# A change to a kernel

A Trainium2 kernel in Tile. Each change is traced through the code before it is run; then its result is given, and at the end why.

## The inputs

From the reference program:

~~~python
D_MODEL = 1024
BATCH = 1
SEQ = 2048
DEPTH = 1
CHUNK = 64
SUB_CHUNK = 16
N_SUB = CHUNK // SUB_CHUNK
N_MEM = 256
M_HEADS = 4
M_DK = 128
M_DV = 128
M_QK = M_HEADS * M_DK
M_WIDTH = M_HEADS * M_DV
CONV_W = 4
G_HEADS = 4
G_DK = 64
G_DV = 128
G_QK = G_HEADS * G_DK
G_WIDTH = G_HEADS * G_DV
G_RANK = 16
G_TAU = 16.0
MIX_WIDTH = M_WIDTH + G_WIDTH
X_HEADS = 4
X_DH = D_MODEL // X_HEADS
D_FF = 4 * D_MODEL
ALPHA = (2.0 * DEPTH) ** 0.25
BETA = (8.0 * DEPTH) ** -0.25
LN_EPS = 1e-5
IN_SIZES = (M_QK, M_QK, M_WIDTH, M_WIDTH, M_HEADS, M_HEADS, G_QK, G_QK, G_WIDTH, G_WIDTH, G_RANK)
IN_COLS = sum(IN_SIZES)
IN_SPLITS = tuple(int(s) for s in np.cumsum(IN_SIZES)[:-1])
kernel_name = "hymba_mlstm_gla_deepnorm_memxattn"
_first_inputs = setup_inputs
_narrow_inputs = setup_inputs
~~~

The reference program's inputs, by name, type and shape:

~~~text
x: float32 [1, 2048, 1024]
mem: float32 [1, 256, 1024]
ln_in_g: float32 [1024]
ln_in_b: float32 [1024]
w_in: float32 [1, 1024, 3608]
conv_w: float32 [1, 4, 1024]
conv_b: float32 [1, 1024]
m_i_bias: float32 [1, 4]
m_f_bias: float32 [1, 4]
m_norm_g: float32 [1, 512]
g_lr_w: float32 [1, 16, 256]
g_lr_b: float32 [1, 256]
g_norm_g: float32 [1, 512]
w_out: float32 [1, 1024, 1024]
ln1_g: float32 [1, 1024]
ln1_b: float32 [1, 1024]
x_wq: float32 [1, 1024, 1024]
x_wk: float32 [1, 1024, 1024]
x_wv: float32 [1, 1024, 1024]
x_wo: float32 [1, 1024, 1024]
ln2_g: float32 [1, 1024]
ln2_b: float32 [1, 1024]
w_ff1: float32 [1, 1024, 4096]
w_ff2: float32 [1, 4096, 1024]
ln3_g: float32 [1, 1024]
ln3_b: float32 [1, 1024]
~~~

## The kernel

This version passes the check below. Parts that the changes do not touch are left out, as marked.

~~~python
from contextlib import ExitStack
import numpy as np
import concourse.bass as bass
from concourse import bass_isa, mybir
from concourse._compat import with_exitstack
from concourse.masks import make_identity
F32 = mybir.dt.float32
F16 = mybir.dt.float16
I32 = mybir.dt.int32
U8 = mybir.dt.uint8
AF = mybir.ActivationFunctionType
ALU = mybir.AluOpType
AX = mybir.AxisListType
P = 128
T = 2048
D = 1024
KC = D // P
NT = T // P
TB = 512
NB = T // TB
CPB = TB // P
NMEM = 256
DFF = 4096
FB = 256
NJ = DFF // FB
ALPHA = 2.0 ** 0.25
EPS = 1e-5
M_SCALE = float(128 ** -0.5)
LEVELS = (64, 32, 16, 8, 4, 2, 1)
EXP_FIELD = 0x7F800000
HEAD_BOUND = 11.5
QK_UP = 2.0 ** 25
PF0 = 2
PF = 1
MA = 0
XO = 1
GA = 2
# ... lines 38 to 44 stand in the diff
    out = np.zeros((P, len(LEVELS), 4, 64), np.float32)
    for i, m in enumerate(LEVELS):
        t = np.array([t for t in range(P) if (t // m) % 2 == 1])[None, :]
        ok = (s // (2 * m) == t // (2 * m)) & ((s // m) % 2 == 0)
        out[:, i] = np.where(ok, 1.0, 0.0)[:, None, :]
    return out.reshape(P, -1)
@with_exitstack
def layer_kernel(ctx: ExitStack, tc, a, out):
    nc = tc.nc
    PSUM = bass.MemoryType.PSUM
    const = ctx.enter_context(tc.tile_pool(name="const", bufs=1))
    sm = ctx.enter_context(tc.tile_pool(name="sm", bufs=3))
    wst = ctx.enter_context(tc.tile_pool(name="wst", bufs=1))
    wsp = ctx.enter_context(tc.tile_pool(name="wsp", bufs=4))
    big = ctx.enter_context(tc.tile_pool(name="big", bufs=4))
    ps = ctx.enter_context(tc.tile_pool(name="ps", bufs=1, space=PSUM))
    dram = ctx.enter_context(tc.tile_pool(name="dram", bufs=1, space=bass.MemoryType.DRAM))
    def ps_mm():
        return ps.tile([P, 512], F32, name="mm", bufs=2)
    def ps_s():
        return ps.tile([P, 512], F32, name="s", bufs=4)
    def ps_o():
        return ps.tile([P, 512], F32, name="o", bufs=2)
    def slab(shape, dt):
        return big.tile(shape, dt, name="slab")
    ident = const.tile([P, P], F32, name="ident")
    make_identity(nc, ident)
    mhalf = const.tile([P, 16], F32, name="mhalf")
    nc.vector.memset(mhalf, -0.5)
    h0_d = [dram.tile([P, D], F32, name=f"h0_d{i}") for i in range(NT)]
    ah2_d = [dram.tile([P, D], F32, name=f"ah2_d{i}") for i in range(NT)]
    y_d = [dram.tile([CPB, P, 8, 2, P], F16, name=f"y_d{b}") for b in range(NB)]
    h2_d = [dram.tile([P, 7, D], F16, name=f"h2_d{i}") for i in range(NT // 2)]
    w1_d = [dram.tile([4, P, 2048], F16, name=f"w1_d{j}") for j in range(NJ)]
    w2_d = [dram.tile([2, P, 2048], F16, name=f"w2_d{j}") for j in range(NJ)]
    nm_d = dram.tile([64, P], F32, name="nm_d")
    sc_d = dram.tile([64, P], F32, name="sc_d")
    glr_d = dram.tile([16, T], F32, name="glr_d")
    wqk_d = [dram.tile([2, P, 2048], F16, name=f"wqk_d{h}") for h in range(4)]
    vo_d = [dram.tile([2, P, 2048], F16, name=f"vo_d{h}") for h in range(4)]
    def pow2(mx, name, k=1, bufs=4, pool=None, bits=14):
        pool = pool or sm
        e = sm.tile([P, k], I32, name="p2e")
        n = sm.tile([P, k], I32, name="p2n")
        s = pool.tile([P, k], I32, name=f"{name}_s", bufs=bufs)
        v = pool.tile([P, k], I32, name=f"{name}_i", bufs=bufs)
        nc.vector.tensor_scalar(e, mx.bitcast(I32), EXP_FIELD, None, ALU.bitwise_and)
        nc.vector.tensor_scalar(n, e, float(64 << 23), -1.0, ALU.max, ALU.mult)
        nc.vector.tensor_scalar(s, n, float((254 + bits) << 23), None, ALU.add)
        nc.vector.tensor_scalar(v, e, float(64 << 23), float(bits << 23), ALU.max, ALU.subtract)
# ... lines 95 to 105 stand in the diff
        return stg
    def split_with(stg, s, hi, lo, pool=False):
        if pool:
            nc.scalar.activation(stg, stg, AF.Copy, scale=s)
            nc.scalar.copy(hi, stg)
            nc.gpsimd.tensor_tensor(lo, stg, hi, ALU.subtract)
        else:
            nc.scalar.activation(hi, stg, AF.Copy, scale=s)
            nc.vector.scalar_tensor_tensor(lo, stg, s, hi, ALU.mult, ALU.subtract)
    def w_pair(pool=None):
        pool = pool or wsp
        return pool.tile([P, 2048], F16, name="whi"), pool.tile([P, 2048], F16, name="wlo")
# ... lines 118 to 126 stand in the diff
            nc.vector.tensor_tensor(iv, v, inv_other, ALU.mult)
            v = iv
        return hi, lo, v
    def mm3(psum, pairs, start=True, stop=True):
        n = len(pairs)
        for i, (lh, ll, rh, rl) in enumerate(pairs):
            nc.tensor.matmul(psum, lhsT=lh, rhs=rh, start=(start and i == 0), stop=False)
            nc.tensor.matmul(psum, lhsT=lh, rhs=rl, start=False, stop=False)
            nc.tensor.matmul(psum, lhsT=ll, rhs=rh, start=False, stop=(stop and i == n - 1))
    def gb_load(pool, g, b, name):
        gt = pool.tile([P, D], F32, name=f"g_{name}")
        bt = pool.tile([P, D], F32, name=f"b_{name}")
        nc.sync.dma_start(gt, g.partition_broadcast(P))
        nc.sync.dma_start(bt, b.partition_broadcast(P))
        return gt, bt
    def ln_scale(gt, bt, name, bits=14):
        m = sm.tile([P, 2], F32, name="lnm")
        absmax(m[:, 0:1], gt)
        absmax(m[:, 1:2], bt)
        bd = sm.tile([P, 1], F32, name="lnb")
        nc.vector.scalar_tensor_tensor(bd, m[:, 0:1], 32.0, m[:, 1:2], ALU.mult, ALU.add)
        s, inv = pow2(bd, name, bufs=1, pool=const, bits=bits)
        nc.scalar.activation(gt, gt, AF.Copy, scale=s)
        nc.scalar.activation(bt, bt, AF.Copy, scale=s)
        ai = const.tile([P, 1], F32, name=f"{name}_a")
        nc.vector.tensor_scalar(ai, inv, ALPHA, None, ALU.mult)
        return inv, ai
    def layer_norm(x, gt, bt, spread=False):
        st = sm.tile([P, 2, 6], F32, name="st")
        mv = sm.tile([P, 2], F32, name="mv")
        rs = sm.tile([P, 2], F32, name="rs")
        for i in range(2):
            nc.vector.bn_stats(st[:, i, :], x[:, i * 512:(i + 1) * 512])
        nc.vector.bn_aggr(mv, st.rearrange("p a b -> p (a b)"))
        nc.vector.tensor_scalar(rs[:, 0:1], mv[:, 1:2], EPS, None, ALU.add)
        nc.gpsimd.tensor_tensor(rs[:, 1:2], rs[:, 0:1], mhalf[:, 0:1], ALU.pow)
        if spread:
            nm = sm.tile([P, 1], F32, name="amx")
            nc.vector.scalar_tensor_tensor(nm, mv[:, 0:1], -1.0, rs[:, 1:2], ALU.mult, ALU.mult)
            nc.scalar.activation(x, x, AF.Identity, scale=rs[:, 1:2], bias=nm)
            nc.gpsimd.tensor_tensor(x, x, gt, ALU.mult)
            nc.gpsimd.tensor_tensor(x, x, bt, ALU.add)
            return
        nc.vector.scalar_tensor_tensor(x, x, mv[:, 0:1], gt, ALU.subtract, ALU.mult)
        nc.vector.scalar_tensor_tensor(x, x, rs[:, 1:2], bt, ALU.mult, ALU.add)
    def hilo(x, hs, scale):
        nc.scalar.activation(hs[:, 0], x, AF.Copy, scale=scale)
        nc.vector.scalar_tensor_tensor(hs[:, 1], x, scale, hs[:, 0], ALU.mult, ALU.subtract)
    def hilo1(x, hs, eng):
        nc.scalar.copy(hs[:, 0], x)
        eng.tensor_tensor(hs[:, 1], x, hs[:, 0], ALU.subtract)
    def to_T(dst, src):
        nc.sync.dma_start_transpose(dst, src)
    inv_y = const.tile([P, 2, NT], F32, name="inv_y")
# ... lines 181 to 183 left out
    with ExitStack() as actx:
# ... lines 185 to 187 left out
        hT = [slab([P, CPB, 2, KC, P], F16) for b in range(2)]
        pxctx, p1ctx = ExitStack(), ExitStack()
        px = pxctx.enter_context(tc.tile_pool(name="px", bufs=1, reuse_waits="tile", side="right"))
        p1 = p1ctx.enter_context(tc.tile_pool(name="p1", bufs=1, reuse_waits="tile", side="right"))
        est = slab([P, 2, 2048], F32)
        ew = slab([P, 4, 2048], F16)
        gt, bt = gb_load(p1, a["ln_in_g"], a["ln_in_b"], "in")
        inv_h0, ai_h0 = ln_scale(gt, bt, "h0")
        def ln_in(i):
            x = p1.tile([P, D], F32, name="x", bufs=NX)
            nc.sync.dma_start(x, a["x"][i * P:(i + 1) * P, :])
            layer_norm(x, gt, bt)
            b, ii = divmod(i, CPB)
            hs = p1.tile([P, 2, D], F16, name="hs", bufs=NHS)
            hilo1(x, hs, nc.vector)
            to_T(hT[b][:, ii].rearrange("p s k t -> p (s k) t"), hs.rearrange("p s d -> p (s d)"))
            nc.sync.dma_start(h0_d[i], x)
        wg = wst.tile([P, 2048], F32, name="stg")[:, 0:KC * 48]
        nc.sync.dma_start(wg, a["w_gate"])
        wg_h = p1.tile([P, KC, 48], F16, name="wg_h")
        wg_l = p1.tile([P, KC, 48], F16, name="wg_l")
        gmx = sm.tile([P, 1], F32, name="wmx")
        absmax(gmx, wg)
        s_wg, v_wg = pow2(all_max(gmx), "wg", bufs=1, pool=const)
        split_with(wg, s_wg, wg_h.rearrange("p k n -> p (k n)"), wg_l.rearrange("p k n -> p (k n)"))
# ... lines 213 to 225 left out
        absmax(bm, mng)
        bm2 = sm.tile([P, 1], F32, name="bm2")
        nc.vector.tensor_scalar(bm2, bm, HEAD_BOUND, None, ALU.mult)
        s_ym, inv_ym = pow2(bm2, "ym", bufs=1, pool=const)
        def gates(b):
            pg = ps_mm()
            mm3(pg[0:48, :], [(wg_h[:, k], wg_l[:, k], hT[b][:, :, 0, k, :], hT[b][:, :, 1, k, :])
                              for k in range(KC)])
            gs = p1.tile([48, TB], F32, name="gs")
            nc.scalar.activation(gs, pg[0:48, :], AF.Copy, scale=inv_g[0:48])
            for h in range(4):
                for r, dst in ((h, li), (4 + h, lf)):
                    nc.sync.dma_start(dst[h * 16 + b * 4:h * 16 + b * 4 + 4, :],
                                      gs[r:r + 1, :].rearrange("o (c t) -> o c t", c=4))
            nc.sync.dma_start(glr_d[:, b * TB:(b + 1) * TB], gs[32:48, :])
        def inproj_fm(b, w, n0, dst, scale):
            pq = ps_mm()
            hi, lo = (t.rearrange("p (k n) -> p k n", k=KC) for t in w)
            mm3(pq, [(hi[:, k, n0:n0 + P], lo[:, k, n0:n0 + P], hT[b][:, :, 0, k, :], hT[b][:, :, 1, k, :])
                     for k in range(KC)])
            nc.scalar.activation(dst, pq, AF.Copy, scale=scale)
        def inproj_tm(b, w, cb):
            hi, lo = (t.rearrange("p (k n) -> p k n", k=KC) for t in w)
            for u in range(2):
                pv = ps_mm()
                for v in range(2):
                    i = u * 2 + v
                    mm3(pv[:, v * 256:(v + 1) * 256],
                        [(hT[b][:, i, 0, k, :], hT[b][:, i, 1, k, :], hi[:, k, :], lo[:, k, :]) for k in range(KC)])
# ... lines 255 to 257 left out
        def m_weights(h):
            qk = prep(a["w_mix"][2 * h], inv_h0, WPOOL)
            vo = prep(a["w_mix"][2 * h + 1], inv_h0, WPOOL)
            return qk, vo
        def m_inproj(h, b, w):
            (qh, ql, qv), (vh, vl, vv) = w
            qk = []
            for j in range(2):
                raw = wk.tile([P, 3 + TB], F32, name="raw", bufs=2)
                inproj_fm(b, (qh, ql), j * P, raw[:, 3:3 + TB], qv)
# ... lines 268 to 272 left out
                nc.gpsimd.tensor_copy(raw_prev[j], raw[:, TB:TB + 3])
                cv = wk.tile([P, TB], F32, name=f"qk{j}", bufs=3)
                cj = cw[:, j * 4 + h]
                nc.vector.tensor_scalar(cv, raw[:, 0:TB], cj[:, 0:1], cj[:, 4:5], ALU.mult, ALU.add)
                for t in range(1, 4):
                    nc.vector.scalar_tensor_tensor(cv, raw[:, t:t + TB], cj[:, t:t + 1], cv, ALU.mult, ALU.add)
# ... lines 279 to 356 left out
        def m_pre(u):
            _, h, b = units[u]
# ... lines 359 to 381 left out
        def m_rec(h, b, blk, u):
# ... lines 383 to 405 left out
            st = sm.tile([P, CPB, 6], F32, name="mst", bufs=2)
            mv = sm.tile([P, CPB, 2], F32, name="mmv")
# ... lines 408 to 414 left out
            t1 = sm.tile([P, CPB], F32, name="mt1")
# ... lines 416 to 418 left out
            t2 = sm.tile([P, CPB], F32, name="mt2")
# ... lines 420 to 433 left out
        def g_setup(p2):
# ... lines 435 to 442 left out
            stg = wst.tile([P, 2048], F32, name="stg")
# ... lines 444 to 458 left out
        def g_inproj(p, b, w):
# ... lines 460 to 478 left out
            mx = sm.tile([P, 2, CPB], F32, name="gmx")
# ... lines 480 to 491 left out
        def g_gate(u):
            _, p, b = units[u]
# ... lines 494 to 498 left out
            t1 = p2.tile([P, TB], F32, name="t1")
# ... lines 500 to 509 left out
        def g_rec(p, b, blk, u):
# ... lines 511 to 568 left out
            ss = sm.tile([P, 2, CPB], F32, name="gss")
            po = [ps_o().rearrange("p (c d) -> p c d", c=CPB) for j in range(2)]
            if True:
                for c in range(CPB):
                    cs = slice(c * P, (c + 1) * P)
                    S = st_g.get(p)
                    last = b * CPB + c == NT - 1
# ... lines 576 to 593 left out
            junk = p2.tile([P, P], F32, name="junk")
# ... lines 595 to 601 left out
            fs = sm.tile([P, CPB], F32, name="gfs")
# ... lines 603 to 614 left out
        def x_mem():
            stg = load_stage(a["memT"], est[:, 0])
            mx = sm.tile([P, 1], F32, name="wmx")
            absmax(mx, stg)
            s, v = pow2(all_max(mx), "mem", bufs=1, pool=const)
            hi = px.tile([P, 2048], F16, name="mem_h")
            lo = px.tile([P, 2048], F16, name="mem_l")
            split_with(stg, s, hi, lo)
            xm["v"] = (hi.rearrange("p (k n) -> p k n", k=KC), lo.rearrange("p (k n) -> p k n", k=KC), v)
        def x_w(n, early=False, wpool=WPOOL, pool=None):
            h, side = divmod(n, 2)
            if pool:
                w1 = prep(a["w_x"][h * 4 + 2 * side], xm["v"][2], wpool, pool.tile([P, 2048], F32, name="stg", bufs=1),
                          w_pair(pool))
                w2 = prep(a["w_x"][h * 4 + 2 * side + 1], None, wpool, pool.tile([P, 2048], F32, name="stg", bufs=1),
# ... lines 630 to 632 left out
            w1 = prep(a["w_x"][h * 4 + 2 * side], xm["v"][2], wpool, est[:, 1] if early else None,
                      (ew[:, 0], ew[:, 1]) if early else None)
            w2 = prep(a["w_x"][h * 4 + 2 * side + 1], None, wpool, None, (ew[:, 2], ew[:, 3]) if early else None)
            xm["w", n] = w1, w2, None
        def x_a(n):
            h, side = divmod(n, 2)
            mh, ml, mv = xm["v"]
            w1, w2, _ = xm["w", n]
# ... lines 641 to 647 left out
            mx = sm.tile([P, 1], F32, name="kmx")
# ... lines 649 to 653 left out
            iv = iq4[:, h:h + 1] if side == 0 else iv4[:, h:h + 1]
            nc.vector.tensor_scalar(iv, w2[2], v, float(2 ** 23), ALU.mult, ALU.mult)
            xm["k", n] = kh, kl
        def x_b(n):
            h, side = divmod(n, 2)
            w1, w2, wo_ = xm.pop(("w", n))
            kh, kl = xm.pop(("k", n))
            oh, ol = (t.rearrange("p (k n) -> p k n", k=2) for t in w2[:2])
            if wo_:
                hi, lo = (wo_.tile([P, 2048], F16, name=f"xo{j}", bufs=1) for j in range(2))
            else:
                hi, lo = w_pair()
            for u in range(4):
# ... lines 667 to 677 left out
                us = slice(u * 512, (u + 1) * 512)
                nc.scalar.activation(hi[:, us], pw, AF.Copy, scale=float(2.0 ** -23))
                nc.vector.scalar_tensor_tensor(lo[:, us], pw, float(2.0 ** -23), hi[:, us], ALU.mult, ALU.subtract)
            dst = wqk_d[h] if side == 0 else vo_d[h]
            nc.sync.dma_start(dst[0], hi)
            nc.sync.dma_start(dst[1], lo)
        def b_out_weights(bw):
            wo = [None] * 8
            mx = sm.tile([P, 2], F32, name="womx")
            for i in range(2):
                stg = load_stage(a["w_out"][i])
                absmax(mx[:, i:i + 1], stg)
            mx1 = sm.tile([P, 1], F32, name="wmx")
            nc.vector.tensor_tensor(mx1, mx[:, 0:1], mx[:, 1:2], ALU.max)
            s_wo, v_wo = pow2(all_max(mx1), "wo", bufs=1, pool=const)
            for i in (1, 0, 2, 3):
                if i != 1:
                    stg = load_stage(a["w_out"][i])
                hi = bw.tile([P, 2, D], F16, name=f"wo_h{i}")
                lo = bw.tile([P, 2, D], F16, name=f"wo_l{i}")
                s = s_wo
                if i >= 2:
                    mx1 = sm.tile([P, 1], F32, name="wmx")
# ... lines 701 to 711 left out
        def b_x_weights():
            out = []
            for src, k in ((wqk_d, KC), (vo_d, 2)):
                dst = []
# ... lines 716 to 724 left out
        def s1(i, pool):
# ... lines 726 to 730 left out
            for n in range(2):
                ns = slice(n * 512, (n + 1) * 512)
                for f0, f1, iv in ((0, 4, inv_m), (4, 6, inv_y[:, 0, i:i + 1]), (6, 8, inv_y[:, 1, i:i + 1])):
                    po = ps_mm()
# ... lines 735 to 737 left out
            hs = wsp.tile([P, 2, D], F16, name="whi")
# ... lines 739 to 755 left out
        def rec(u):
            kind, h, b = units[u]
            if kind == "m":
                m_rec(h, b, blks.pop(u), u)
            else:
                g_rec(h, b, blks.pop(u), u)
# ... lines 762 to 780 left out
        hT += [slab([P, CPB, 2, KC, P], F16) for b in (2, 3)]
# ... lines 782 to 799 left out
        for u in range(len(units)):
            if u + GA < len(units) and units[u + GA][0] == "g":
                g_gate(u + GA)
            for uu in (u, u + MA):
                if uu < len(units) and units[uu][0] == units[u][0] == "m" and uu not in mpre:
                    m_pre(uu)
            rec(u)
            if not XO and xa:
                x_b(xa.pop())
            if nu < len(units):
                if units[nu][0] == "g" and gla is None:
# ... lines 811 to 815 left out
            if XO and xa:
                x_b(xa.pop())
            if nx < 8:
                x_a(nx)
                xa.append(nx)
# ... lines 821 to 823 left out
            if units[u] == ("g", 1, NB - 1):
                gla.close()
                bw = b2ctx.enter_context(tc.tile_pool(name="bw", bufs=1, reuse_waits="tile", side="right"))
# ... lines 827 to 830 left out
    with ExitStack() as bctx:
        bx = bctx.enter_context(tc.tile_pool(name="bx", bufs=1, reuse_waits="tile"))
        g2, b2 = gb_load(bx, a["ln2_g"], a["ln2_b"], "2")
        inv_h2, ai_h2 = ln_scale(g2, b2, "h2", 12)
# ... lines 835 to 837 left out
        nc.vector.tensor_reduce(ivm, iv4, axis=AX.X, op=ALU.max)
        svm = sm.tile([P, 1], I32, name="svm")
        nc.vector.tensor_scalar(svm, ivm.bitcast(I32), -1.0, float(254 << 23), ALU.mult, ALU.add)
# ... lines 841 to 844 left out
        def s2(i):
# ... lines 846 to 850 left out
            for u in range(2):
                pp = ps_o()
                for v in range(2):
                    h = u * 2 + v
                    mm3(pp[:, v * 256:(v + 1) * 256],
                        [(h1T[:, 0, k * P:(k + 1) * P], h1T[:, 1, k * P:(k + 1) * P], wqk[h][0][:, k], wqk[h][1][:, k])
                         for k in range(KC)])
                nc.vector.tensor_reduce(mx4[:, u * 2:u * 2 + 2], pp.rearrange("p (h m) -> p h m", h=2), axis=AX.X,
# ... lines 859 to 861 left out
                for v in range(2):
                    h = u * 2 + v
                    nc.scalar.activation(e[:, h], pp[:, v * 256:(v + 1) * 256], AF.Exp, scale=c4[:, h:h + 1],
                                         bias=nb4[:, h:h + 1], accum_out=sum4[:, h:h + 1])
# ... lines 866 to 868 left out
            hs = bx.tile([P, 2, D], F16, name="hs2")
            for h in range(4):
                hilo(e[:, h], hs[:, :, h * NMEM:(h + 1) * NMEM], r4[:, h:h + 1])
            pT = bx.tile([P, 2, KC * P], F16, name="pT")
            to_T(pT.rearrange("p s (k t) -> p (s k) t", t=P), hs.rearrange("p s d -> p (s d)"))
            es_[i] = pT
        def s3(i):
            r, pT = rs_.pop(i)[0], es_.pop(i)
            for n in range(2):
                ns = slice(n * 512, (n + 1) * 512)
                po = ps_s()
                mm3(po, [(pT[:, 0, f * P:(f + 1) * P], pT[:, 1, f * P:(f + 1) * P], vo[f // 2][0][:, f % 2, ns],
                          vo[f // 2][1][:, f % 2, ns]) for f in range(8)])
                nc.vector.scalar_tensor_tensor(r[:, ns], po, inv_o, r[:, ns], ALU.mult, ALU.add)
            layer_norm(r, g2, b2)
# ... lines 884 to 886 left out
            r0, r1 = even[0], r
            fm = wst.tile([P, 2048], F32, name="stg")
            t1, t2, t3, t4 = (fm[:, k * 512:(k + 1) * 512] for k in range(4))
            a0, a1, c0, c1_ = r0[:, 0:512], r0[:, 512:D], r1[:, 0:512], r1[:, 512:D]
            nc.gpsimd.tensor_tensor(t1, c0, a0, ALU.subtract)
            nc.gpsimd.tensor_tensor(t3, c1_, c0, ALU.subtract)
            nc.vector.tensor_tensor(t2, c1_, t1, ALU.subtract)
            nc.vector.tensor_tensor(t4, a1, t2, ALU.subtract)
            for k, src in ((0, r0), (2, c1_), (3, fm[:, 0:D]), (5, fm[:, D:2 * D])):
                n = src.shape[-1] // 512
                hs = bx.tile([P, 2, 2, 512], F16, name="hs3", bufs=2)[:, 0:n]
                src = src.rearrange("p (n c) -> p n c", n=n)
                nc.scalar.copy(hs[:, :, 0], src)
                nc.vector.tensor_tensor(hs[:, :, 1], src, hs[:, :, 0], ALU.subtract)
                nc.gpsimd.dma_start(h2_d[i // 2][:, k:k + n], hs.rearrange("p n s c -> p n (s c)"))
            for ii, rr in ((i - 1, r0), (i, r1)):
                nc.scalar.activation(rr, rr, AF.Copy, scale=ai_h2)
                nc.gpsimd.dma_start(ah2_d[ii], rr)
        even = [None]
        c1ctx = ExitStack()
        forms, acc = {}, [None] * NT
        ORDER = (0, 4, 5, 3, 1, 2, 6)
        def c_form(t, half, f):
            for p in range(4):
                to_T(t[:, p].rearrange("p s k t -> p (s k) t"), h2_d[half * 4 + p][:, f])
# ... lines 912 to 1032 stand in the diff
        accs = []
        for n in range(2):
# ... lines 1035 to 1092 stand in the diff
        return w.reshape(k // P, P, n).transpose(1, 0, 2).reshape(P, -1)
    x = inp["x"][0]
    w_in = inp["w_in"][0]
    mixb = []
    for h in range(4):
        c = slice(h * P, (h + 1) * P)
        mixb.append(tk(np.concatenate([w_in[:, 0:512][:, c], w_in[:, 512:1024][:, c]], 1)))
        mixb.append(tk(np.concatenate([w_in[:, 1024:1536][:, c], w_in[:, 1536:2048][:, c]], 1)))
    for p in range(2):
        c = slice(p * P, (p + 1) * P)
        c2 = slice(p * 256, (p + 1) * 256)
        mixb.append(tk(np.concatenate([w_in[:, 2056:2312][:, c], w_in[:, 2312:2568][:, c]], 1)))
        mixb.append(tk(w_in[:, 2568:3080][:, c2]))
        mixb.append(tk(w_in[:, 3080:3592][:, c2]))
    wgate = tk(np.concatenate([w_in[:, 2048:2056], np.zeros((D, 24), w_in.dtype), w_in[:, 3592:3608]], 1))
    wx = []
    for h in range(4):
        c = slice(h * 256, (h + 1) * 256)
        wx += [tk(inp["x_wk"][0][:, c]), tk(inp["x_wq"][0][:, c].T), tk(inp["x_wv"][0][:, c]), tk(inp["x_wo"][0][c, :])]
    wff = []
    for j in range(NJ):
        c = slice(j * FB, (j + 1) * FB)
        w1 = tk(inp["w_ff1"][0][:, c]).reshape(P, KC, 2, P).transpose(0, 2, 1, 3).reshape(P, -1)
        wff += [w1, tk(inp["w_ff2"][0][c, :])]
    conv = np.concatenate([inp["conv_w"][0], inp["conv_b"]], 0)
    conv = conv.T.reshape(8, P, 5).transpose(1, 0, 2).reshape(P, 40)
    cneg = np.where(np.arange(P)[:, None] <= np.arange(P)[None, :], 0.0, -1e30).astype(np.float32)
    arr = dict(
# ... lines 1121 to 1125 left out
        w_x=np.stack(wx), w_ff=np.stack(wff),
# ... lines 1127 to 1131 left out
    return {k: np.ascontiguousarray(v) for k, v in arr.items()}
def kernel(**inputs):
# ... lines 1134 to 1136 left out
    inp = {k: np.asarray(v) for k, v in inputs.items()}
# ... lines 1138 to 1140 left out
    for k, v in arr.items():
        feeds[f"in_{k}"] = v
        aps[k] = nc.dram_tensor(f"in_{k}", v.shape, mybir.dt.from_np(v.dtype), kind="ExternalInput").ap()
    out = nc.dram_tensor("out_0", (T, D), F32, kind="ExternalOutput").ap()
# ... lines 1145 to 1147 left out
    return np.asarray(r.results[0]["out_0"]).reshape(1, T, D)
~~~

## The check

Each version is built for the chip and then run in the instruction-level simulator with its race detector on. The run must end, and the outputs must be finite and agree with the reference within bounds. A version can fail by a data race, a semaphore race, a deadlock, NaN or inf, wrong values, a read of memory that it has not written, or a refusal by the build. The simulator fills memory that was never written with NaN and refuses most reads of bytes that still belong to an earlier tile. Tile gives a tile its slot at its first write; tiles of one tag take their slots in the order in which the code first writes them, while other ready work may be reordered; a deadlock over slots is found when the kernel is built.

## Change 1, to the kernel above

~~~diff
--- before.py
+++ after.py
@@ -38,7 +38,7 @@
 XE = 1
 NX = 5
 NSA = 2
-NSF = 2
+NSF = 1
 NHS = 3
 def level_masks():
     s = np.arange(P)[:, None]
@@ -95,11 +95,23 @@
         return s.bitcast(F32), v.bitcast(F32)
     def absmax(dst, src):
         nc.vector.tensor_reduce(dst, src, axis=AX.X, op=ALU.max, apply_absolute_value=True)
+    def sq_bound(dst, src, junk):
+        nc.scalar.activation(junk, src, AF.Square, accum_out=dst)
+    def pow2r(ss, name, bufs=4, bits=14):
+        e = sm.tile([P, 1], I32, name="p2e")
+        s = sm.tile([P, 1], I32, name=f"{name}_s", bufs=bufs)
+        v = sm.tile([P, 1], I32, name=f"{name}_i", bufs=bufs)
+        nc.vector.tensor_scalar(e, ss.bitcast(I32), 24, 23, ALU.logical_shift_right, ALU.logical_shift_left)
+        nc.vector.tensor_scalar(s, e, -1.0, float((190 + bits) << 23), ALU.mult, ALU.add)
+        nc.vector.tensor_scalar(v, e, float((64 - bits) << 23), None, ALU.add)
+        return s.bitcast(F32), v.bitcast(F32)
     def all_max(mx):
         r = sm.tile([P, 1], F32, name="amx")
         nc.gpsimd.partition_all_reduce(r, mx, P, bass_isa.ReduceOp.absmax)
         return r
     def load_stage(src, stg=None):
+        if src is None:
+            return stg
         if stg is None:
             stg = wst.tile([P, 2048], F32, name="stg")
         nc.sync.dma_start(stg, src)
@@ -118,9 +130,9 @@
     def prep(src, inv_other=None, pool=False, stg=None, pair=None):
         stg = load_stage(src, stg)
         mx = sm.tile([P, 1], F32, name="wmx")
+        hi, lo = pair or w_pair()
         absmax(mx, stg)
         s, v = pow2(all_max(mx), "w", bufs=10)
-        hi, lo = pair or w_pair()
         split_with(stg, s, hi, lo, pool)
         if inv_other is not None:
             iv = sm.tile([P, 1], F32, name="winv", bufs=10)
@@ -912,121 +924,165 @@
             forms[half, f] = t
         def form_tile(pool, name):
             return pool.tile([P, 4, 2, 4, P], F16, name=name)
-        def form_slabs():
-            out = []
-            for n in range(2):
-                t = slab([P, 2, 4, 2, 4, P], F16)
-                out += [t[:, 0], t[:, 1]]
-            return out
-        def w1_prep(j, half):
-            pairs = [w_pair() for _ in range(2)]
-            (sh, sl), (ah, al) = pairs
-            if half:
-                for d, t in zip(w1_d[j], (sh, sl, ah[:, 0:1536], al[:, 0:1536])):
-                    nc.sync.dma_start(t, d[:, 0:t.shape[-1]])
-            else:
-                stg = load_stage(a["w_ff"][2 * j])
-                mx = sm.tile([P, 1], F32, name="wmx")
-                absmax(mx, stg)
-                s, v = pow2(all_max(mx), "w", bufs=10, bits=12)
-                iv = wiv[:, j:j + 1]
-                nc.vector.tensor_tensor(iv, v, inv_h2, ALU.mult)
-                w1s[j] = iv
-                w4 = stg.rearrange("p (f k n) -> p f k n", f=2, k=KC)
-                a11, a12, a21, a22 = (w4[:, f, k * 4:k * 4 + 4].rearrange("p k n -> p (k n)")
-                                      for f in range(2) for k in range(2))
-                split_with(stg[:, 0:D], s, ah[:, 0:D], al[:, 0:D])
-                split_with(a22, s, ah[:, D:D + 512], al[:, D:D + 512])
-                nc.gpsimd.tensor_tensor(a22, a21, a22, ALU.add)
-                nc.gpsimd.tensor_tensor(a21, a11, a21, ALU.subtract)
-                nc.gpsimd.tensor_tensor(a11, a22, a11, ALU.subtract)
-                nc.gpsimd.tensor_tensor(a12, a12, a11, ALU.subtract)
-                split_with(stg, s, sh, sl)
-                for d, t in zip(w1_d[j], (sh, sl, ah[:, 0:1536], al[:, 0:1536])):
-                    nc.sync.dma_start(d[:, 0:t.shape[-1]], t)
+        def form_stage(t):
+            return t.bitcast(F16).rearrange("p (i s k t) -> p i s k t", i=4, s=2, k=4)
+        wv = inv_y.rearrange("p a b -> p (a b)")
+        w1t, w2t, stgs, us = {}, {}, [None, None], []
+        zt = []
+        def w1_new(j):
+            w1t[j] = [w_pair() for _ in range(2)]
+        def w1_forms(j):
+            (sh, sl), (ah, al) = w1t[j]
             fs = {}
             for name, (h_, l_), k in (("A11", (ah, al), 0), ("A12", (ah, al), 1), ("A22", (ah, al), 2),
                                       ("S2", (sh, sl), 0), ("S4", (sh, sl), 1), ("S3", (sh, sl), 2),
                                       ("S1", (sh, sl), 3)):
                 fs[name] = tuple(t[:, k * 512:(k + 1) * 512].rearrange("p (k n) -> p k n", k=4) for t in (h_, l_))
-            return fs, w1s[j]
-        w1s, w2s = {}, {}
-        wiv = inv_y.rearrange("p a b -> p (a b)")
-        def w2_prep(pool, j, half):
-            pair = w_pair2(pool)
-            if half:
-                for d, t in zip(w2_d[j], pair):
-                    nc.sync.dma_start(t, d)
-            else:
-                hi, lo, v = prep(a["w_ff"][2 * j + 1], pair=pair)
-                w2s[j] = wiv[:, NJ + j:NJ + j + 1]
-                nc.vector.tensor_copy(w2s[j], v)
-                for d, t in zip(w2_d[j], pair):
-                    nc.sync.dma_start(d, t)
-            return pair[0], pair[1], w2s[j]
-        def w_pair2(pool):
-            return (pool.tile([P, 2048], F16, name="w2h", bufs=2), pool.tile([P, 2048], F16, name="w2l", bufs=2))
-        cz = [None]
-        def ffn1(j, half, w1):
-            fs, iv1 = w1
+            return fs
+        def w1_tasks(j, stg):
+            (sh, sl), (ah, al) = w1t[j]
+            q = {}
+            w4 = stg.rearrange("p (f k n) -> p f k n", f=2, k=KC)
+            a11, a12, a21, a22 = (w4[:, f, k * 4:k * 4 + 4].rearrange("p k n -> p (k n)")
+                                  for f in range(2) for k in range(2))
+            def bound():
+                q["m"] = sm.tile([P, 1], F32, name="wmx")
+                sq_bound(q["m"], stg, sh)
+            def scale():
+                q["s"], v = pow2r(all_max(q["m"]), "w", bufs=10, bits=12)
+                nc.vector.tensor_tensor(wv[:, j:j + 1], v, inv_h2, ALU.mult)
+            def split_a():
+                split_with(stg[:, 0:D], q["s"], ah[:, 0:D], al[:, 0:D])
+            def split_b():
+                split_with(a22, q["s"], ah[:, D:D + 512], al[:, D:D + 512])
+                for d, t in ((2, ah), (3, al)):
+                    nc.sync.dma_start(w1_d[j][d][:, 0:1536], t[:, 0:1536])
+            def sums_a():
+                nc.gpsimd.tensor_tensor(a22, a21, a22, ALU.add)
+                nc.gpsimd.tensor_tensor(a21, a11, a21, ALU.subtract)
+            def sums_b():
+                nc.gpsimd.tensor_tensor(a11, a22, a11, ALU.subtract)
+                nc.gpsimd.tensor_tensor(a12, a12, a11, ALU.subtract)
+            def split_s():
+                split_with(stg, q["s"], sh, sl)
+                if j + 1 < NJ:
+                    w1_load(j + 1)
+                for d, t in ((0, sh), (1, sl)):
+                    nc.sync.dma_start(w1_d[j][d], t)
+            def last():
+                split_with(stg, q["s"], sh, sl)
+                for d, t in ((0, sh), (1, sl)):
+                    nc.sync.dma_start(w1_d[j][d], t)
+            return dict(bound=bound, scale=scale, split_a=split_a, split_b=split_b, sums_a=sums_a, sums_b=sums_b,
+                        split_s=split_s, last=last)
+        def w1_load(j):
+            nc.sync.dma_start(stgs[0] if j == 0 else stgs[1], a["w_ff"][2 * j])
+        def w2_load(j):
+            nc.sync.dma_start(stgs[0], a["w_ff"][2 * j + 1])
+        def w1_reload(j):
+            w1_new(j)
+            (sh, sl), (ah, al) = w1t[j]
+            for d, t in enumerate((sh, sl, ah[:, 0:1536], al[:, 0:1536])):
+                nc.sync.dma_start(t, w1_d[j][d][:, 0:t.shape[-1]])
+        def w2_tasks(j):
+            stg = stgs[0]
+            hi, lo = w2t[j]
+            q = {}
+            def bound():
+                q["m"] = sm.tile([P, 1], F32, name="wmx")
+                sq_bound(q["m"], stg, hi)
+            def scale():
+                q["s"], v = pow2r(all_max(q["m"]), "w", bufs=10)
+                nc.vector.tensor_copy(wv[:, NJ + j:NJ + j + 1], v)
+            def split():
+                split_with(stg, q["s"], hi, lo)
+                if j + 1 < NJ:
+                    w2_load(j + 1)
+                for d, t in ((0, hi), (1, lo)):
+                    nc.sync.dma_start(w2_d[j][d], t)
+            return dict(bound=bound, scale=scale, split=split)
+        def w2_reload(j):
+            for d in range(2):
+                nc.sync.dma_start(w2t[j][d], w2_d[j][d])
+        def ffn1(j, half, extra):
+            fs = w1_forms(j)
             def prod(wn, f, odd):
                 wh, wl = fs[wn]
                 t = forms[half, f]
                 bank = ps_o() if odd else ps_mm()
                 mm3(bank, [(wh[:, k], wl[:, k], t[:, :, 0, k, :], t[:, :, 1, k, :]) for k in range(4)])
                 return bank
-            z = [cz[0].tile([P, TB], F32, name=f"z{k}") for k in range(4)]
-            c11, u2, u3, c22 = z
+            def tasks(k):
+                for t in extra.get(k, ()):
+                    t()
+            c11, u2, u3, c22 = zt
             mx = sm.tile([P, 4], F32, name="zmx")
             def relu2(k):
-                nc.vector.scalar_tensor_tensor(z[k], z[k], 0.0, z[k], ALU.max, ALU.mult, accum_out=mx[:, k:k + 1])
+                nc.scalar.activation(zt[k], zt[k], AF.Relu)
+                nc.scalar.activation(zt[k], zt[k], AF.Square, accum_out=mx[:, k:k + 1])
             nc.scalar.copy(c11, prod("A11", 0, 0))
+            tasks(0)
             nc.vector.tensor_tensor(u2, prod("S2", 4, 1), c11, ALU.add)
+            tasks(1)
             nc.vector.tensor_tensor(u3, prod("S3", 5, 0), u2, ALU.add)
+            tasks(2)
             nc.scalar.copy(c22, prod("S1", 3, 1))
             nc.gpsimd.tensor_tensor(u2, u2, c22, ALU.add)
             nc.gpsimd.tensor_tensor(c22, c22, u3, ALU.add)
+            tasks(3)
             nc.vector.tensor_tensor(c11, prod("A12", 1, 0), c11, ALU.add)
             relu2(0)
             relu2(3)
+            tasks(4)
             nc.vector.tensor_tensor(u2, prod("S4", 2, 1), u2, ALU.add)
             relu2(1)
+            tasks(5)
             nc.vector.tensor_tensor(u3, prod("A22", 6, 0), u3, ALU.add)
             relu2(2)
-            return z, mx, iv1
-        def ffn_u(z, mx, iv1, w2):
-            mx1 = sm.tile([P, 1], F32, name="umx")
-            nc.vector.tensor_reduce(mx1, mx, axis=AX.X, op=ALU.max)
-            s, v = pow2(all_max(mx1), "u")
-            iv = sm.tile([P, 1], F32, name="uiv", bufs=3)
-            nc.vector.tensor_scalar(iv, v, iv1, iv1, ALU.mult, ALU.mult)
-            nc.vector.tensor_tensor(iv, iv, w2[2], ALU.mult)
-            uh = cz[0].tile([P, 4, TB], F16, name="uh", bufs=2)
-            ul = cz[0].tile([P, 4, TB], F16, name="ul", bufs=2)
-            for k in range(4):
-                split_with(z[k], s, uh[:, k], ul[:, k])
-            return uh, ul, iv
+            tasks(6)
+            return mx
+        def u_tasks(j, mx, u):
+            q = {}
+            def scale():
+                mx1 = sm.tile([P, 1], F32, name="umx")
+                nc.vector.tensor_reduce(mx1, mx, axis=AX.X, op=ALU.max)
+                q["s"], v = pow2(all_max(mx1), "u")
+                iv1 = wv[:, j:j + 1]
+                nc.vector.tensor_scalar(u[2], v, iv1, iv1, ALU.mult, ALU.mult)
+                nc.vector.tensor_tensor(u[2], u[2], wv[:, NJ + j:NJ + j + 1], ALU.mult)
+            def split(k):
+                split_with(zt[k], q["s"], u[0][:, k], u[1][:, k])
+            return [scale] + [lambda k=k: split(k) for k in range(4)]
         for i in range(2, NT + 2):
             if i < NT:
                 s1(i, bx)
             if i == NT:
                 b2ctx.close()
                 c1 = c1ctx.enter_context(tc.tile_pool(name="c1", bufs=1, reuse_waits="tile", side="right"))
-                cz[0] = c1
-                for f in ORDER[:3]:
+                for f in ORDER[:6]:
                     c_form(form_tile(c1, f"hf{f}"), 0, f)
-            if i == NT - 1:
-                w1_0 = w1_prep(0, 0)
             if i == 2:
                 s2(0)
             if i - 1 < NT:
                 s2(i - 1)
             if i == NT:
-                for f, t in zip(ORDER[3:], form_slabs()):
-                    c_form(t, 0, f)
+                za, zb = slab([P, 4096], F32), slab([P, 4096], F32)
+                stgs[1] = za[:, 0:2048]
+                zt += [za[:, 2048 + k * 512:2560 + k * 512] for k in range(4)]
+                c_form(form_stage(zb[:, 0:2048]), 0, ORDER[6])
+                ua = zb[:, 2048:4096].bitcast(F16).rearrange("p (s k t) -> p s k t", s=2, k=4)
+                w1_load(1)
             if i == NT + 1:
-                z_0 = ffn1(0, 0, w1_0)
+                mx_0 = ffn1(0, 0, {})
             s3(i - 2)
+            if i == NT - 1:
+                stgs[0] = wst.tile([P, 2048], F32, name="stg")
+                w1_new(0)
+                w1_load(0)
+                t = w1_tasks(0, stgs[0])
+                for k in ("bound", "scale", "split_a", "split_b", "sums_a", "sums_b"):
+                    t[k]()
+                t["last"]()
     with ExitStack() as cctx:
         cctx.enter_context(c1ctx)
         cc_ = cctx.enter_context(tc.tile_pool(name="cc", bufs=1, reuse_waits="tile"))
@@ -1035,58 +1091,153 @@
             t = slab([P, 4, D], F32)
             accs += [t[:, i] for i in range(4)]
         accs += [cc_.tile([P, D], F32, name=f"acc{k}") for k in range(NSA)]
-        spare = [form_tile(cc_, f"hs{k}") for k in range(NSF)]
+        ub = cc_.tile([P, 2, 4, TB], F16, name="ub")
+        w2s = [cc_.tile([P, 2, 2048], F16, name=f"w2{k}") for k in range(2)]
+        spare = form_tile(cc_, "hs")
+        uiv = [sm.tile([P, 1], F32, name=f"uiv{k}", bufs=1) for k in range(3)]
+        ubuf = [(t[:, 0], t[:, 1], iv) for t, iv in zip((ua, ub), uiv)]
         def c_acc(ii):
             acc[ii] = accs[ii % len(accs)]
             nc.sync.dma_start(acc[ii], ah2_d[ii])
-        def ffn2_tile(ii, items, last):
+        def ffn2_tile(ii, uu, w2, k):
             p, q = divmod(ii % 8, 2)
-            for uu, w2 in items:
-                uh, ul, iv = uu
-                w2h, w2l = (t.rearrange("p (k n) -> p k n", k=2) for t in w2[:2])
-                for n in range(2):
-                    ns = slice(n * 512, (n + 1) * 512)
-                    po = ps_s()
-                    mm3(po, [(uh[:, 2 * f + q, p * P:(p + 1) * P], ul[:, 2 * f + q, p * P:(p + 1) * P], w2h[:, f, ns],
-                              w2l[:, f, ns]) for f in range(2)])
-                    nc.vector.scalar_tensor_tensor(acc[ii][:, ns], po, iv, acc[ii][:, ns], ALU.mult, ALU.add)
-            if last:
-                layer_norm(acc[ii], g3, b3_, ii >= 8 and ii % 2 == 1)
-                nc.sync.dma_start(out[ii * P:(ii + 1) * P, :], acc[ii])
-        def ffn2(half, items, last):
-            for ii in range(half * 8, half * 8 + 8):
-                ffn2_tile(ii, items, last)
+            uh, ul, iv = uu
+            w2h, w2l = (t.rearrange("p (k n) -> p k n", k=2) for t in w2)
+            for n in range(2):
+                ns = slice(n * 512, (n + 1) * 512)
+                po = ps_s()
+                mm3(po, [(uh[:, 2 * f + q, p * P:(p + 1) * P], ul[:, 2 * f + q, p * P:(p + 1) * P], w2h[:, f, ns],
+                          w2l[:, f, ns]) for f in range(2)])
+                nc.vector.scalar_tensor_tensor(acc[ii][:, ns], po, iv, acc[ii][:, ns], ALU.mult, ALU.add)
+        def ln3(ii, spread):
+            x = acc[ii]
+            st = sm.tile([P, 2, 6], F32, name="st")
+            mv = sm.tile([P, 2], F32, name="mv")
+            rs = sm.tile([P, 2], F32, name="rs")
+            def stats():
+                for i in range(2):
+                    nc.vector.bn_stats(st[:, i, :], x[:, i * 512:(i + 1) * 512])
+                nc.vector.bn_aggr(mv, st.rearrange("p a b -> p (a b)"))
+                nc.vector.tensor_scalar(rs[:, 0:1], mv[:, 1:2], EPS, None, ALU.add)
+                nc.gpsimd.tensor_tensor(rs[:, 1:2], rs[:, 0:1], mhalf[:, 0:1], ALU.pow)
+            def apply():
+                if spread:
+                    nm = sm.tile([P, 1], F32, name="amx")
+                    nc.vector.scalar_tensor_tensor(nm, mv[:, 0:1], -1.0, rs[:, 1:2], ALU.mult, ALU.mult)
+                    nc.scalar.activation(x, x, AF.Identity, scale=rs[:, 1:2], bias=nm)
+                    nc.gpsimd.tensor_tensor(x, x, g3, ALU.mult)
+                    nc.gpsimd.tensor_tensor(x, x, b3_, ALU.add)
+                else:
+                    nc.vector.scalar_tensor_tensor(x, x, mv[:, 0:1], g3, ALU.subtract, ALU.mult)
+                    nc.vector.scalar_tensor_tensor(x, x, rs[:, 1:2], b3_, ALU.mult, ALU.add)
+                nc.sync.dma_start(out[ii * P:(ii + 1) * P, :], x)
+            return stats, apply
         for ii in range(8):
             c_acc(ii)
-        w2_0 = w2_prep(cc_, 0, 0)
-        w1n = w1_prep(1, 0)
-        pend = (ffn_u(*z_0, w2_0), w2_0)
+        w2_load(0)
         g3, b3_ = gb_load(cc_, a["ln3_g"], a["ln3_b"], "3")
-        for half in range(2):
-            for j in range(NJ):
-                if half == 0 and j == 0:
-                    continue
-                z = ffn1(j, half, w1n)
-                if half == 1 and j == 0:
-                    ffn2(0, [pend], True)
-                    for ii in range(8 + NSA, 16):
-                        c_acc(ii)
-                elif half == 1 and j == NJ - 1:
-                    held = pend
-                else:
-                    ffn2(half, [pend], False)
-                w2 = w2_prep(cc_, j, half)
-                if j + 1 < NJ:
-                    w1n = w1_prep(j + 1, half)
-                elif half == 0:
-                    w1n = w1_prep(0, 1)
-                    slots = spare + [forms[0, f] for f in ORDER]
-                    for f, t in zip(ORDER, slots):
-                        c_form(t, 1, f)
-                    for ii in range(8, 8 + NSA):
-                        c_acc(ii)
-                pend = (ffn_u(*z, w2), w2)
-        ffn2(1, [held, pend], True)
+        with tc.manual_schedule():
+            w2t[0] = [w2s[0][:, k] for k in range(2)]
+            t2 = w2_tasks(0)
+            u0 = u_tasks(0, mx_0, ubuf[0])
+            w1_new(1)
+            t1 = w1_tasks(1, stgs[1])
+            t1["bound"]()
+            t1["scale"]()
+            t1["split_a"]()
+            t1["split_b"]()
+            t1["sums_a"]()
+            t1["sums_b"]()
+            t1["split_s"]()
+            t2["bound"]()
+            t2["scale"]()
+            t2["split"]()
+            for t in u0:
+                t()
+            pend = [(ubuf[0], w2t[0])]
+            n = 0
+            slots = None
+            for half in range(2):
+                for j in range(NJ):
+                    if half == 0 and j == 0:
+                        continue
+                    n += 1
+                    ex = {}
+                    if half == 0:
+                        w2t[j] = [w2s[n % 2][:, k] for k in range(2)]
+                        t2 = w2_tasks(j)
+                        if j + 1 < NJ:
+                            w1_new(j + 1)
+                            t1 = w1_tasks(j + 1, stgs[1])
+                            ex = {0: [t1["bound"], t1["scale"]], 1: [t2["bound"], t1["split_a"], t2["scale"]],
+                                  2: [t1["split_b"], t1["sums_a"]], 3: [t1["sums_b"], t2["split"]],
+                                  5: [t1["split_s"]]}
+                        else:
+                            w1_reload(0)
+                            slots = [spare, form_stage(stgs[1])] + [forms[0, f] for f in ORDER]
+                            ex = {0: [lambda: c_form(slots[1], 1, ORDER[1]), t2["bound"], t2["scale"]],
+                                  1: [t2["split"], lambda: c_form(slots[2], 1, ORDER[2])]}
+                            for k in range(3, 7):
+                                ex[k - 1] = [lambda k=k: c_form(slots[k], 1, ORDER[k])]
+                    else:
+                        w2t[j] = [w2s[n % 2][:, k] for k in range(2)]
+                        if j == NJ - 1:
+                            w2t[j] = [forms[0, ORDER[6]].rearrange("p i s k t -> p (i s k t)")[:, k * 2048:(k + 1) * 2048]
+                                      for k in range(2)]
+                        if j + 1 < NJ:
+                            w1_reload(j + 1)
+                    u = ubuf[n % 2]
+                    if half == 1 and j == NJ - 1:
+                        uc = forms[0, ORDER[5]].rearrange("p i s k t -> p (i s k t)").rearrange(
+                            "p (s k t) -> p s k t", s=2, k=4)
+                        u = (uc[:, 0], uc[:, 1], uiv[2])
+                    mx = ffn1(j, half, ex)
+                    if half == 0 and j == NJ - 4:
+                        c_form(spare, 1, ORDER[0])
+                    if half == 1 and j < NJ - 1 or half == 1:
+                        w2_reload(j)
+                    ut = u_tasks(j, mx, u)
+                    ut[0]()
+                    ut = ut[1:]
+                    if half == 1 and j >= NJ - 2:
+                        for t in ut:
+                            t()
+                        pend.append((u, w2t[j]))
+                        continue
+                    lo, ln = (0 if half == 0 or j == 0 else 8), None
+                    for k in range(8):
+                        ffn2_tile(lo + k, *pend[0], k)
+                        if half == 1 and j == 0:
+                            if ln:
+                                ln()
+                                if k - 1 + 10 < 16:
+                                    c_acc(k - 1 + 10)
+                            st_, ln = ln3(k, k % 4 != 0)
+                            st_()
+                        if 1 <= k and ut:
+                            ut.pop(0)()
+                    if ln:
+                        ln()
+                    if half == 0 and j == NJ - 1:
+                        for ii in (8, 9):
+                            c_acc(ii)
+                    pend = [(u, w2t[j])]
+            ln = None
+            for k in range(8):
+                items = pend
+                if k == 0:
+                    for kk in (0, 1):
+                        for p_ in pend[:2]:
+                            ffn2_tile(8 + kk, *p_, kk)
+                if k < 2:
+                    items = pend[2:]
+                for p_ in items:
+                    ffn2_tile(8 + k, *p_, k)
+                if ln:
+                    ln()
+                st_, ln = ln3(8 + k, k % 2 == 0)
+                st_()
+            ln()
 def host_arrays(inp):
     def tk(w):
         k, n = w.shape
~~~

### Trace

1. The diff, hunk by hunk.
 - `NSF` goes from 2 to 1.
 - New helpers `sq_bound` (ScalarE Square with an accumulator) and `pow2r` (power-of-two scale from a sum of squares, tags `p2e`, `w_s`, `w_i`); `load_stage` returns `stg` when `src` is None.
 - `prep` takes its `w_pair()` before `absmax`.
 - `form_slabs`, `w1_prep`, `w2_prep`, `w_pair2` and `ffn_u` give way to task closures. Staging is now held in `stgs[0]` and `stgs[1]`, the z tiles in `zt`.
 - The second-phase loop (`for i in range(2, NT + 2)`) loads six forms into `c1`, takes slabs `za` and `zb`, and at `i == NT - 1` takes `stgs[0]` from `wst`, tag `stg`.
 - The last phase adds `ub`, `w2s`, one spare form, `uiv` and `ln3`, all run under `tc.manual_schedule()`.

2. `pow2r` arithmetic. For a sum of squares with exponent field E, `(bits >> 24) << 23` gives field E//2. `s` has field 190 + bits - E//2 and `v` has E//2 + 64 - bits. The fields sum to 254, so the product is 1. With E = 127 + 2a the quotient is 63 + a, so `s` is 2^(bits - a). An even E differs by at most one step. The root of the sum is below 2^(a+1), so scaled weights stay below 2^15, inside fp16. The junk output into `sh` or `hi` holds squares of small unscaled weights and is overwritten by the later split. The scales close.

3. `prep`. Does the earlier `w_pair()` change anything? A slot is taken at the first write, which is still in `split_with`. Nothing changes.

4. Slabs. `za` and `zb` are [P, 4096] F32, 16 KiB per partition. `hT` is 4·2·8·128 halves, also 16 KiB. The tag has four slots; `za`, `zb` and the two `accs` slabs fill them once the slabs of `wqk` and `vo` are finished with. `za` carries `stgs[1]` (columns 0 to 2047) and z0 to z3 (512 each up to 4096). `zb` carries the form for `ORDER[6]` and `ua`. The columns are disjoint and the total fits.

5. The `stg` tag. The pool is `wst = ctx.enter_context(tc.tile_pool(name="wst", bufs=1))`, so `stg` has one slot. Its users in the second phase are `fm = wst.tile([P, 2048], F32, name="stg")` in `s3` and the new `stgs[0] = wst.tile([P, 2048], F32, name="stg")`. Since `fm` combines `r0 = even[0]` with the current `r`, and stores `ii` in `(i - 1, i)`, it belongs to the odd calls of `s3`.

6. Loop trips, NT = 16.
 - i = 15: `s3(13)` writes and reads `fm`; then `stgs[0]` is created and `w1_load(0)` writes it, so it takes the slot after `fm` of pair 6.
 - i = 16: `s3(14)` is the even half of the last pair.
 - i = 17: `ffn1(0, 0, {})`, then `s3(15)` creates a new `fm`, whose first write is `nc.gpsimd.tensor_tensor(t1, c0, a0, ALU.subtract)`. It needs the only `stg` slot, so `stgs[0]` must be released first.

7. When is `stgs[0]` last used? Is it finished after `t["last"]()` at i = 15? No. In the last phase `w2_load(0)` writes `stgs[0]` again, `w2_tasks(j)` takes `stg = stgs[0]`, and each `split` calls `w2_load(j + 1)`. The last uses are `t2["bound"]` and `t2["split"]` of j = 15, run inside `ffn1(15, 0, ex)` in half 0. This is one tile object throughout, never taken afresh, and a tile's release depends on all of its accessors. The slot is therefore not free until `w2_tasks(15).split` has read it.

8. Could that release simply come later than `fm`'s wait, with `s3(15)` pushed back? Outside the manual region other ready work may be reordered, so the question is whether anything before `split` of j = 15 needs `s3(15)`. After `ffn1(12, 0)`, `c_form(spare, 1, ORDER[0])` runs for `j == NJ - 4`. It reads `h2_d[half * 4 + p]` for p = 0 to 3, so `h2_d[7]`. That buffer is written only in `s3(15)` by `nc.gpsimd.dma_start(h2_d[i // 2][:, k:k + n], ...)`, some of it straight from `fm`.

9. `ex` of j = 15 adds a second read. `c_form(slots[1], 1, ORDER[1])` stands before `t2["bound"]` in `tasks(0)` and also reads `h2_d[7]`. The half-1 forms thus come before the last reads of `stgs[0]` in a region marked `tc.manual_schedule()`. That region's own instructions and the instructions of `s3(15)` also share the in-order VectorE, ScalarE and GpSimd queues.

10. The circle. `fm` of `s3(15)` waits for the release of `stgs[0]`. The release waits for the w2 split of j = 15. The w2 tasks stand in code after `s3(15)` on the same engines, and they likely wait for some of its work. Before the change, the `stg` tile of each feed-forward weight was loaded, split and abandoned, so the next user could take the slot.

11. Could `fm` get the slot before `stgs[0]`? `w1_load(0)` is written at i = 15 and `fm` at i = 17, and tiles of one tag are first written in code order. `ffn1(0, 0, {})` also needs the weights from `stgs[0]`. The order stands.

12. Remaining places.
 - The single `spare` and the reuse of `forms[0, f]` follow `ORDER`: `slots[2]` overwrites `forms[0, 0]` after product A11, and later slots follow their consumers.
 - `w2t[15]` in half 1 uses the `ORDER[6]` form in `zb`. Half 1's seven forms use `spare`, `stgs[1]` and `forms[0, ORDER[0..4]]`, so that one and `ORDER[5]` are free.
 - `uiv[2]` and `uc` serve the last u only.
 - PSUM tags keep 2, 4 and 2 banks, and each accumulation of `ffn1` and `ffn2_tile` owns its tile.

13. Weighing. The one-slot `stg` tag now holds a tile from i = 15 to the end of half 0, while `s3(15)` asks for another in between. This is certain on every schedule and is met at slot allocation, before any value could be wrong. The forecast is a deadlock over that slot, found when the kernel is built.

Verdict before the run: it deadlocks (chance of passing: 7 in 100).

### Result

The version deadlocked.

~~~text
DeadlockException: Deadlock detected!
Tile stg_16599 (needed by I-16600, InstTensorTensor from kernel.py::903) is waiting for a slot of tag 'stg' (without tag= or offset=, a tile's tag is its name) of pool 'wst' (bufs=1); all of that tag's slots are held by stg_16170.
Tile mm_16822 (needed by I-16823, InstMatmult from kernel.py::145) is waiting for a slot of tag 'mm' (without tag= or offset=, a tile's tag is its name) of pool 'ps' (bufs=2); all of that tag's slots are held by mm_16727, mm_16779.
If the tiles on a line above must be live at the same time, raise bufs= for their tag or give some of them another tag.
  line 1296, in kernel: with tile.TileContext(nc) as tc:
~~~

## Trying a fix

Steps 5 to 10 already found it. In the message, stg_16599 is `fm` of `s3(15)`, first written at line 903 by I-16600. stg_16170 is `stgs[0]`, holding the only `stg` slot of `wst`. The waiting mm_16822 (line 145) is likely a follower.

~~~diff
--- before.py
+++ after.py
@@ -1135,4 +1135,5 @@
         for ii in range(8):
             c_acc(ii)
+        stgs[0] = wst.tile([P, 2048], F32, name="stg")
         w2_load(0)
         g3, b3_ = gb_load(cc_, a["ln3_g"], a["ln3_b"], "3")
~~~

The tile taken at i = 15 now ends with the split in `last`, so `fm` of `s3(15)` can take the slot. The fresh `stgs[0]` follows `fm` and serves every w2 load; `w2_tasks` reads the list after the replacement. No space is added, since the tag keeps one slot. The risk is a second fault hidden until now in the manual region, such as its slot order or a left-out user; the printed tags and buffers there trace cleanly. Chance of passing: 77 in 100.

The patched version passed the check.

The pass confirms that a fresh `stgs[0]` after `fm` cures the fault, though the patched version was not run on a chip. It also bears out that the `mm` wait followed from the first, without showing the chain. The added line gives up no part of the change: the staging closures stay, and the one order it brings, `w2_load(0)` after the last use of `fm`, is what one slot needs. No other printed place needs mending.

## Why change 1 failed

The message's own wording gives the first half of the rule: a tile waits while all slots of its tag are held. The second half comes from Tile's releases: a hold lasts until every accessor of that tile object has run. Before the change the slot was protected by `load_stage`, which took a new `stg` tile for each feed-forward weight, and by `w1_prep` and `w2_prep`, which dropped it after the split.

On a chip. The build stops while the instructions are being ordered, so no program exists and nothing reaches a chip.

The trace in hindsight. At least three sentences are inexact, and none of them decides the verdict. Step 7 says that each `split` calls `w2_load(j + 1)`, but `if j + 1 < NJ` skips it for j = 15. Step 8 says that some of `h2_d[7]` is written straight from `fm`, but the DMA's source is `hs`, the F16 hi and lo copy of it. Step 9 says that the half-1 forms come before the last reads of `stgs[0]`; that holds for `ORDER[0]` and `ORDER[1]`, while the other five `c_form` calls stand after `t2["split"]`. Steps 5 to 10 decided it.

The result confirms the held slot and the waiting TensorTensor. The message does not print the intermediate links that steps 8 to 10 give, and the patched version keeps those transposes. The trace did not foresee the `mm` line. Step 12 named no second fault, and the pass shows none.

To carry over. When a change makes one tile object serve several phases, list every tile of the same tag that is first written between its first and last access, and compare with `bufs`. Where the phases need no common data, a fresh `tile()` call per phase lets the earlier tile be released after its own last access.
